# A change to a kernel

A Trainium2 kernel in Tile for eight cores. Each change is traced through the code before it is run; then its result is given, and at the end why.

## The inputs

From the reference program:

~~~python
D_MODEL = 1024
BATCH = 1
SEQ = 256
DEPTH = 2
HEAD_DIM = 64
N_HEADS = D_MODEL // HEAD_DIM
N_HEADS_A = N_HEADS // 2
N_HEADS_B = N_HEADS - N_HEADS_A
WIDTH_A = N_HEADS_A * HEAD_DIM
WIDTH_B = N_HEADS_B * HEAD_DIM
CHUNK = 128
Q_BLOCK = 128
CONV_WIDTH = 3
CONV_DIM = D_MODEL
D_FF = ((8 * D_MODEL // 3 + 127) // 128) * 128
MACARON_WEIGHT = 0.5
N_SUB = 3
N_EVEN = (DEPTH + 1) // 2
N_ODD = DEPTH // 2
EPS = 1e-6
kernel_name = "hybrid_gmlp_stickbreak_shortconv_macaron_adaln"
_drawn_inputs = setup_float32
def setup_float32(seed: int = 0) -> dict:
    key = jax.random.key(0)
    ks = jax.random.split(key, 18)
    f32 = jnp.float32
    D = D_MODEL
    def nrm(k, shape, fan_in):
        return jax.random.normal(k, shape, f32) * (fan_in ** -0.5)
    return {
        "x": jax.random.normal(ks[0], (BATCH, SEQ, D), f32),
        "c": jax.random.normal(ks[1], (BATCH, D), f32),
        "mod_w": nrm(ks[2], (DEPTH, D, 3 * N_SUB * D), D) * 0.5,
        "mod_b": 0.02 * jax.random.normal(ks[3], (DEPTH, 3 * N_SUB * D), f32),
        "norm_g": 1.0 + 0.02 * jax.random.normal(ks[4], (DEPTH, N_SUB, D), f32),
        "ffn_w_gate": nrm(ks[5], (DEPTH, 2, D, D_FF), D),
        "ffn_w_up": nrm(ks[6], (DEPTH, 2, D, D_FF), D),
        "ffn_w_down": nrm(ks[7], (DEPTH, 2, D_FF, D), D_FF),
        "hy_w_in": nrm(ks[8], (N_EVEN, D, 2 * WIDTH_A + 3 * WIDTH_B), D),
        "hy_w_out": nrm(ks[9], (N_EVEN, WIDTH_A + WIDTH_B, D), WIDTH_A + WIDTH_B),
        "gm_vnorm_g": 1.0 + 0.02 * jax.random.normal(ks[10], (N_EVEN, WIDTH_A), f32),
        "gm_w_s": nrm(ks[11], (N_EVEN, N_HEADS_A, CHUNK, CHUNK), CHUNK),
        "gm_b_s": 1.0 + 0.02 * jax.random.normal(ks[12], (N_EVEN, N_HEADS_A, CHUNK), f32),
        "sc_w_in": nrm(ks[13], (N_ODD, D, 3 * CONV_DIM), D),
        "sc_conv_w": nrm(ks[14], (N_ODD, CONV_WIDTH, CONV_DIM), CONV_WIDTH),
        "sc_w_out": nrm(ks[15], (N_ODD, CONV_DIM, D), CONV_DIM),
        "final_norm_g": 1.0 + 0.02 * jax.random.normal(ks[16], (D,), f32),
    }
def setup_float32(seed=0):
    import zlib
    import numpy as np
    out = dict(_drawn_inputs(seed))
    spreads = {}
    factors = {'norm_g': 3.909, 'gm_vnorm_g': 8.0, 'gm_b_s': 8.0, 'final_norm_g': 2.86}
    for name, (base, spread) in spreads.items():
        noise = np.random.default_rng([zlib.crc32(name.encode()), seed]).standard_normal(out[name].shape)
        drawn = base * np.exp(spread * noise) if base else spread * noise
        out[name] = __import__('jax').numpy.asarray(drawn.astype(out[name].dtype))
    for name, factor in factors.items():
        out[name] = (out[name] * factor).astype(out[name].dtype)
    return out
def setup_inputs():
    return {k: jnp.asarray(v).astype(jnp.bfloat16) for k, v in setup_float32(0).items()}
~~~

## The kernel

This version passes the check below.

~~~python
import ml_dtypes
import concourse.bass as bass
from concourse import mybir
AX = ("core_a", "core_b", "hbm")
BF = mybir.dt.bfloat16
F32 = mybir.dt.float32
I32 = mybir.dt.int32
ACTF = mybir.ActivationFunctionType
ALU = mybir.AluOpType
EPS = 1e-6
RT2 = 0.7071067811865476
RC, RB, RD = 0.375520930155361, -3.3344021456118926, 4.997370068788901
def input_shard_spec():
    return {
        "c": (None, AX),
        "mod_w": (None, AX, None),
        "ffn_w_gate": (None, None, None, AX),
        "ffn_w_up": (None, None, None, AX),
        "ffn_w_down": (None, None, AX, None),
        "gm_vnorm_g": (None, AX),
        "gm_w_s": (None, AX, None, None),
        "gm_b_s": (None, AX, None),
        "sc_conv_w": (None, None, AX),
        "sc_w_out": (None, AX, None),
    }
NP = 2
PT = 256 // NP
TO = PT // 8
NE = PT + TO
FF = 352
CH = [(0, 128), (128, 128), (256, 96)]
GROUPS = [list(range(8))]
WARM0 = 22
FREE = 10
LATE = 26
def kernel(tc, ins, outs):
    nc = tc.nc
    with (
        tc.manual_schedule(),
        tc.sbuf_pool(name="w", bufs=1) as wp,
        tc.sbuf_pool(name="work", bufs=2) as sp,
        tc.psum_pool(name="ps", bufs=1) as pp,
    ):
        build(tc, nc, ins, outs, wp, sp, pp)
def build(tc, nc, ins, outs, wp, sp, pp):
    out = outs[0]
    DMA = mybir.DependencyInfo(mybir.DependencyClass.Sync, mybir.DependencyReason.DATA)
    FW = [(wp.tile([128, 8, FF], BF, name=f"wg{n}"), wp.tile([128, 8, FF], BF, name=f"wu{n}"),
           wp.tile([128, 3, 1024], BF, name=f"wd{n}")) for n in range(3)]
    FW.append(FW[0])
    hq = wp.tile([128, 8, 128], BF, name="hq")
    hk = wp.tile([128, 8, 128], BF, name="hk")
    hv = wp.tile([128, 8, 128], BF, name="hv")
    ho = wp.tile([128, 1024], BF, name="ho")
    scw = wp.tile([128, 3, 8, 128], BF, name="scw")
    sco = wp.tile([128, 1024], BF, name="sco")
    wsr = wp.tile([128, 128], BF, name="wsr")
    gcol = wp.tile([128, 1], BF, name="gcol")
    bsr = wp.tile([1, 128], BF, name="bsr")
    idg = wp.tile([128, 192], BF, name="idg")
    cw = wp.tile([128, 3], BF, name="cw")
    vec0 = wp.tile([72, 128], BF, name="vec0")
    vec1 = wp.tile([72, 128], BF, name="vec1")
    vecn = wp.tile([56, 128], BF, name="vecn")
    csb = wp.tile([128, 1], BF, name="csb")
    xs = wp.tile([128, 2, 1024], BF, name="xs")
    xo = wp.tile([TO, NP, 1024], BF, name="xo")
    loads = []
    issued = []
    hold = []
    P = {}
    def dma(o, i):
        d = nc.sync.dma_start(out=o, in_=i)
        gates = [hold.pop()] if hold else []
        if len(issued) >= FREE:
            gates.append(issued[-(3 if len(issued) < LATE else 2)])
        for g in gates:
            tc.add_manual_dep(d.ins, g.ins.name, DMA, reason="pace loads")
        issued.append(d)
        return d
    def need(key):
        while any(k == key for k, _ in loads):
            loads.pop(0)[1]()
    def q(key, f):
        loads.append((key, f))
    modw_tiles = {}
    def load_mod(l, parts):
        for part in parts:
            def f(part=part):
                t = sp.tile([128, 1024], BF, name="modw", bufs=5)
                modw_tiles[l, part] = t
                dma(t[:], ins["mod_w"][l, :, part * 1024:(part + 1) * 1024])
            q(f"m{l}{part}", f)
    def load_gu(n, between=None):
        l, s = divmod(n, 2)
        g, u, _ = FW[n]
        for h in range(2):
            if h and between is not None:
                between(1)
            for nm, t in (("ffn_w_gate", g), ("ffn_w_up", u)):
                q(f"gu{n}", lambda nm=nm, t=t, h=h: dma(
                    t[:, h * 4:(h + 1) * 4, :],
                    ins[nm][l, s, h * 512:(h + 1) * 512, :].rearrange("(k p) f -> p k f", p=128)))
    def load_d(n):
        l, s = divmod(n, 2)
        d = FW[n][2]
        for k in range(2):
            q(f"d{n}", lambda k=k: dma(d[:, k, :], ins["ffn_w_down"][l, s, k * 128:k * 128 + 128, :]))
        q(f"d{n}", lambda: dma(d[0:96, 2, :], ins["ffn_w_down"][l, s, 256:352, :]))
    def load_hy():
        W = ins["hy_w_in"][0, :, :].rearrange("(k p) f -> p k f", p=128)
        for t, c0, base in ((hq, 0, 1024), (hk, 0, 1536), (hq, 64, 0), (hv, 0, 2048), (hv, 64, 512)):
            q("hy", lambda t=t, c0=c0, base=base: dma(t[:, :, c0:c0 + 64], W[:, :, bass.ds(P["id"] * 64 + base, 64)]))
    def load_ho():
        q("ho", lambda: dma(ho[64:128, :], ins["hy_w_out"][0, bass.ds(P["id"] * 64, 64), :]))
        q("ho", lambda: dma(ho[0:64, :], ins["hy_w_out"][0, bass.ds(P["id"] * 64 + 512, 64), :]))
    def load_sc():
        W = ins["sc_w_in"][0, :, :].rearrange("(k p) f -> p k f", p=128)
        for g in (1, 2, 0):
            for h in range(2):
                q("sc", lambda g=g, h=h: dma(scw[:, g, h * 4:h * 4 + 4, :], W[:, h * 4:h * 4 + 4, bass.ds(P["id"] * 128 + g * 1024, 128)]))
        q("sc", lambda: dma(cw[:], ins["sc_conv_w"][0, :, :].rearrange("j p -> p j")))
        q("so", lambda: dma(sco[:], ins["sc_w_out"][0, :, :]))
    def load_x(j):
        q(f"x{j}", lambda: dma(xs[:, j, :], ins["x"][0, j * 128:(j + 1) * 128, :]))
    load_mod(0, [0, 1])
    load_x(0)
    load_gu(0, load_x)
    load_mod(0, [2])
    load_d(0)
    load_mod(0, [3, 4])
    load_hy()
    load_mod(0, [5])
    load_ho()
    load_mod(0, [6, 7, 8])
    load_gu(1)
    load_d(1)
    load_mod(1, range(6))
    load_gu(2)
    load_d(2)
    load_sc()
    load_mod(1, [6, 7, 8])
    load_gu(3)
    load_d(3)
    nc.scalar.dma_start(out=csb[:], in_=ins["c"][0:1, :].rearrange("a p -> p a"))
    nc.scalar.preload_act_table(ACTF.Silu)
    need("x0")
    nc.sync.dma_start(out=vec0[:], in_=ins["mod_b"][0:1, :].rearrange("a (r p) -> (a r) p", p=128))
    nc.sync.dma_start(out=vecn[0:48, :], in_=ins["norm_g"][:, :, :].flatten().rearrange("(r p) -> r p", p=128))
    nc.sync.dma_start(out=vecn[48:56, :], in_=ins["final_norm_g"][:].rearrange("(r p) -> r p", p=128))
    for _ in range(1):
        loads.pop(0)[1]()
    ident = wp.tile([128, 128], BF, name="ident")
    ones = wp.tile([128, 128], BF, name="ones")
    epsr = wp.tile([128, TO], BF, name="epsr")
    maskb = wp.tile([128, 256], F32, name="maskb")
    mincl = wp.tile([128, 128], F32, name="mincl")
    nc.gpsimd.memset(ident[:], 1.0)
    nc.gpsimd.affine_select(out=ident[:], in_=ident[:], compare_op=ALU.is_equal, fill=0.0, base=0,
                            pattern=[[-1, 128]], channel_multiplier=1)
    nc.vector.memset(ones[:], 1.0)
    hi = float(ml_dtypes.bfloat16(1024 * EPS / 128))
    nc.vector.memset(epsr[:], hi)
    nc.vector.memset(epsr[0:1, :], hi + (1024 * EPS - 128 * hi))
    nc.vector.memset(hk[:, :, 64:128], 0.0)
    NS = 6
    hrt = {(i, X): wp.tile([128, 8 + (X == 0), 8, TO], BF, name=f"hr{i}_{X}") for i in range(1, NS) for X in range(NP)}
    h0 = [wp.tile([128, 8, NE if X == 0 else PT], BF, name=f"h0_{X}") for X in range(NP)]
    rrt = {(i, X): wp.tile([128, 8 + (X == 0), TO], F32, name=f"rr{i}_{X}") for i in range(NS) for X in range(NP)}
    arecv = {(i, X): wp.tile([128, 8, 8, TO], BF, name=f"ar{i}_{X}") for i in range(NS) for X in range(NP)}
    MG = [(0, [0, 1]), (0, [2]), (0, [3, 4]), (0, [5]), (0, [6, 7, 8]), (1, [0, 1, 2]), (1, [3, 4, 5]), (1, [6, 7, 8])]
    mrecv = [wp.tile([128, 8, 8 * len(g)], F32, name=f"mr{j}") for j, (_, g) in enumerate(MG)]
    fin = [wp.tile([PT, 1024], BF, name=f"fin{X}") for X in range(NP)]
    finr = [wp.tile([PT, 1], F32, name=f"finr{X}") for X in range(NP)]
    xpt = [pp.tile([128, 8, TO], F32, name=f"xp{X}") for X in range(NP)]
    xp = [t[:] for t in xpt]
    shared = [t[:, 0:8] for t in (*hrt.values(), *(rrt[k] for k in hrt))] + [t[:] for t in (*arecv.values(), *mrecv, *fin, *finr)]
    with tc.collective(replica_groups=GROUPS, shared_outs=shared, sems=len(shared)) as cc:
        sems = list(cc.sems)
        def allgather(dst, src, pat):
            r = sems.pop(0)
            inc = cc.remote_dma_broadcast_einops(dst, src, remote_sem=r, repeat=pat)
            cc.wait_inc(r, inc, acquire=[dst])
        def alltoall(dst, src):
            r = sems.pop(0)
            inc = cc.remote_dma_broadcast_einops(
                dst[:].rearrange("p s k t -> p s (k t)"), src[:].rearrange("p s k t -> p s (k t)"),
                remote_sem=r, rearrange="R p S f -> S p R f")
            cc.wait_inc(r, inc, acquire=[dst[:]])
        def rsq(x, shape, tag, y, col=False):
            a = sp.tile(shape, F32, name=f"rs_a{tag}")
            v = nc.vector
            v.tensor_scalar(out=y.bitcast(I32), in0=x.bitcast(I32), scalar1=-0.5, scalar2=1597463007.0, op0=ALU.mult, op1=ALU.add)
            yield
            if col:
                v.tensor_scalar(out=a[:], in0=y, scalar1=y, scalar2=x, op0=ALU.mult, op1=ALU.mult)
                yield
                v.tensor_scalar(out=a[:], in0=a[:], scalar1=RB, scalar2=a[:], op0=ALU.add, op1=ALU.mult)
                yield
                v.tensor_scalar(out=y, in0=a[:], scalar1=RD, scalar2=y, op0=ALU.add, op1=ALU.mult)
            else:
                v.tensor_tensor(out=a[:], in0=y, in1=y, op=ALU.mult)
                yield
                v.tensor_tensor(out=a[:], in0=a[:], in1=x, op=ALU.mult)
                yield
                v.scalar_tensor_tensor(out=a[:], in0=a[:], scalar=RB, in1=a[:], op0=ALU.add, op1=ALU.mult)
                yield
                tip[0] = v.scalar_tensor_tensor(out=y, in0=a[:], scalar=RD, in1=y, op0=ALU.add, op1=ALU.mult)
        tip = [None]
        def drain(g):
            for _ in g:
                pass
        def steps(g, n):
            for _ in range(n):
                next(g, None)
        M = [wp.tile([128, 72], F32, name=f"M{l}") for l in range(2)]
        GS = [wp.tile([128, 24], F32, name=f"GS{l}") for l in range(2)]
        GT = [wp.tile([128, 24], F32, name=f"GT{l}") for l in range(2)]
        MB = [wp.tile([128, 72], F32, name=f"MB{l}") for l in range(2)]
        NG = wp.tile([128, 56], F32, name="NG")
        cond = wp.tile([128, 1], BF, name="cond")
        nc.scalar.activation(cond[:], csb[:], ACTF.Silu)
        def gtile():
            return pp.tile([128, 3, NE], F32, name="g", tag="g", bufs=5)
        def vec_t(dst, src, n, scale):
            p = pp.tile([128, 128], F32, name="s", tag="s")
            nc.tensor.matmul(p[:, 0:n], src[0:n, :], ident[0:n, 0:n], start=True, stop=True)
            nc.scalar.activation(dst[:, 0:n], p[:, 0:n], ACTF.Copy, scale=scale)
        def mod_send(j, g=False):
            l, parts = MG[j]
            n = 8 * len(parts)
            p = gtile()[:, 0, :] if g else pp.tile([128, 128], F32, name="s", tag="s")[:]
            for a, part in enumerate(parts):
                need(f"m{l}{part}")
                w = modw_tiles[l, part]
                for kt in range(8):
                    m = nc.tensor.matmul(p[:, a * 8 + kt:a * 8 + kt + 1], w[:, kt * 128:(kt + 1) * 128], cond[:], start=True, stop=True)
                    if j == 0 and a == 1 and kt == 2:
                        hold.append(m)
            s = wp.tile([128, n], F32, name=f"ms{j}")
            e = nc.scalar.activation(s[:], p[:, 0:n], ACTF.Copy)
            allgather(mrecv[j][:], s[:], "R p n -> S p R n")
            return e
        def mod_recv(j):
            l, parts = MG[j]
            c0, n = parts[0] * 8, 8 * len(parts)
            t = sp.tile([128, 32], F32, name="modsum")
            nc.vector.tensor_reduce(out=t[:, 0:n], in_=mrecv[j][:].rearrange("p r n -> p n r"), axis=mybir.AxisListType.X, op=ALU.add)
            nc.vector.tensor_tensor(out=M[l][:, c0:c0 + n], in0=t[:, 0:n], in1=MB[l][:, c0:c0 + n], op=ALU.add)
            for part in parts:
                s, kind = divmod(part, 3)
                m = M[l][:, part * 8:(part + 1) * 8]
                i = l * 3 + s
                if kind == 0:
                    if i == 1:
                        nc.vector.tensor_copy(hrt[i, 0][:, 8, :, 0:2], m.unsqueeze(2).to_broadcast([128, 8, 2]))
                    else:
                        nc.vector.tensor_copy(hrt[i, 0][:, 8, :, 0] if i else h0[0][:, :, PT], m)
                elif kind == 1:
                    nc.vector.scalar_tensor_tensor(out=GS[l][:, s * 8:s * 8 + 8], in0=m, scalar=1.0,
                                                   in1=NG[:, i * 8:i * 8 + 8], op0=ALU.add, op1=ALU.mult)
                else:
                    nc.vector.tensor_scalar(out=GT[l][:, s * 8:s * 8 + 8], in0=m, scalar1=(1.0 if s == 1 else 0.5), scalar2=None, op0=ALU.mult)
        def warm(n):
            p = gtile()
            for _ in range(n):
                nc.tensor.matmul(p[:, 0, 0:128], ones[:], ones[:], start=True, stop=True)
        warm(WARM0)
        mod_send(0)
        need("gu0")
        P["id"] = nc.sync.partition_id()
        for j in range(NP):
            dma(xo[:, j, :], ins["x"][0, bass.ds(P["id"] * TO + j * PT, TO), :])
        nc.sync.dma_start(out=gcol[64:128, :], in_=ins["gm_vnorm_g"][0:1, :].rearrange("a p -> p a"))
        nc.sync.dma_start(out=bsr[:], in_=ins["gm_b_s"][0, 0:1, :])
        nc.sync.dma_start(out=vec1[:], in_=ins["mod_b"][1:2, :].rearrange("a (r p) -> (a r) p", p=128))
        need("m02")
        nc.sync.dma_start(out=wsr[:], in_=ins["gm_w_s"][0, 0, :, :])
        need("hy")
        warm(4)
        vec_t(MB[0], vec0, 72, 1.0)
        vec_t(NG, vecn, 56, 32.0 * RC)
        xT = [None] * 4
        sq0 = [sp.tile([128, 8, 128], BF, name=f"sq0{j}", bufs=1) for j in range(2)]
        nc.vector.memset(h0[0][:, :, PT:NE], 0.0)
        nc.vector.memset(rrt[0, 0][:, 8, :], 1.0)
        def xpose(j):
            for hf in range(2):
                xT[j * 2 + hf] = p = pp.tile([128, 4, 128], F32, name="g", tag="g", bufs=5)
                for k4 in range(4):
                    kt = hf * 4 + k4
                    nc.tensor.matmul(p[:, k4, :], xs[:, j, kt * 128:(kt + 1) * 128], ident[:], start=True, stop=True)
            for hf in range(2):
                nc.scalar.activation(sq0[j][:, hf * 4:hf * 4 + 4, :], xT[j * 2 + hf][:], ACTF.Square)
        def scale0(j):
            for hf in range(2):
                g = GS[0][:, hf * 4:hf * 4 + 4].unsqueeze(2).to_broadcast([128, 4, 128])
                nc.vector.tensor_tensor(out=h0[j][:, hf * 4:hf * 4 + 4, 0:128], in0=xT[j * 2 + hf][:], in1=g, op=ALU.mult)
        xpose(0)
        mod_recv(0)
        scale0(0)
        warm(8)
        def stat0(j):
            p = pp.tile([128, 128], F32, name="s", tag="s")[:]
            nc.tensor.matmul(p, ones[:], epsr[:].unsqueeze(1).to_broadcast([128, 8, TO]), start=True, stop=False)
            for kt in range(8):
                nc.tensor.matmul(p, ones[:], sq0[j][:, kt, :], start=False, stop=(kt == 7))
            return rsq(p, [128, 128], "0", rrt[0, j][:, 0:8, :].rearrange("p s t -> p (s t)"))
        drain(stat0(0))
        for i in range(1, NS):
            nc.gpsimd.memset(hrt[i, 0][:, 8, :, :], 0.0)
            nc.gpsimd.memset(rrt[i, 0][:, 8, :], 1.0)
        nc.gpsimd.memset(rrt[1, 0][:, 8, 1:2], RT2)
        nc.gpsimd.memset(maskb[:], 0.0)
        nc.gpsimd.affine_select(out=maskb[:, 128:256], in_=maskb[:, 128:256], compare_op=ALU.is_gt, fill=-30000.0, base=0,
                                pattern=[[-1, 128]], channel_multiplier=1)
        nc.gpsimd.memset(mincl[:], 1.0)
        nc.gpsimd.affine_select(out=mincl[:], in_=mincl[:], compare_op=ALU.is_ge, fill=0.0, base=0,
                                pattern=[[1, 128]], channel_multiplier=-1)
        def ncol(i, X):
            return NE if X == 0 else PT
        def hrhs(i, X, kt):
            return h0[X][:, kt, :] if i == 0 else hrt[i, X][:, :, kt, :]
        def rrow(i, X, a=None):
            r = rrt[i, X][:].rearrange("p s t -> p (s t)")
            return r if a is None else r.unsqueeze(1).to_broadcast([128, a, ncol(i, X)])
        def outproj(i, X, parts, stat=None, early=5):
            l, s = divmod(i, 3)
            snd = sp.tile([128, 8, 8, TO], BF, name="snd", bufs=2)
            nw = iter(())
            np_ = min(len(parts), 3)
            grp = ((0, 3), (3, 3), (6, 2))
            ps = [pp.tile([128, dn, PT], F32, name="g", tag="g", bufs=5) for _, dn in grp]
            def mm(gi, aa):
                d0, dn = grp[gi]
                for k4 in range(dn):
                    for a in aa:
                        w, r = parts[a]
                        nc.tensor.matmul(ps[gi][:, k4, :], w(d0 + k4), r, start=(a == 0 and k4 == 0), stop=(a == np_ - 1),
                                         skip_group_check=True)
            first, last = (range(np_ - 1), range(np_ - 1, np_)) if np_ > 1 else (range(1), None)
            for gi in range(3):
                mm(gi, first)
                if gi == 1 and stat is not None:
                    nw = stat()
            steps(nw, early)
            for gi, (d0, dn) in enumerate(grp):
                if last is not None:
                    mm(gi, last)
                if gi == 0:
                    for k4 in range(dn):
                        nc.scalar.activation(snd[:, :, k4, :], ps[0][:, k4, :].rearrange("p (s t) -> p s t", s=8), ACTF.Copy,
                                             scale=GT[l][:, s * 8 + k4:s * 8 + k4 + 1])
                else:
                    g = GT[l][:, s * 8 + d0:s * 8 + d0 + dn].unsqueeze(1).unsqueeze(3).to_broadcast([128, 8, dn, TO])
                    tip[0] = nc.vector.tensor_tensor(out=snd[:, :, d0:d0 + dn, :], in0=ps[gi][:].rearrange("p k (s t) -> p s k t", s=8),
                                            in1=g, op=ALU.mult)
            alltoall(arecv[i, X], snd)
            drain(nw)
        def red(i, X, nl=1):
            for s in range(8):
                nc.tensor.matmul(xp[X].rearrange("p k t -> p (k t)"), ident[:],
                                 arecv[i, X][:, s, :, :].rearrange("p k t -> p (k t)"),
                                 start=False, stop=(s == 7), skip_group_check=True)
            hb = sp.tile([128, 8, TO], BF, name="hb")
            if i < 5:
                l, s = divmod(i + 1, 3)
                g = GS[l][:, s * 8:s * 8 + 8]
            else:
                g = NG[:, 48:56]
            tip[0] = nc.vector.tensor_tensor(out=hb[:], in0=xp[X], in1=g.unsqueeze(2).to_broadcast([128, 8, TO]), op=ALU.mult)
            sq = sp.tile([128, 8, TO], BF, name="sq")
            e = nc.scalar.activation(sq[:], xp[X], ACTF.Square)
            if i < 5:
                allgather(hrt[i + 1, X][:, 0:8].rearrange("p s k t -> p s (k t)"), hb[:].rearrange("p k t -> p (k t)"),
                          "R p f -> S p R f")
            return sq, hb, e
        def stat(i, X, sq, e, nl=0):
            p = pp.tile([128, 128], F32, name="s", tag="s")
            st = p[:, 0:TO]
            nc.tensor.matmul(st, ones[:], epsr[:], start=True, stop=False)
            for kt in range(8):
                nc.tensor.matmul(st, ones[:], sq[:, kt, :], start=False, stop=(kt == 7))
            y = sp.tile([128, TO], F32, name="rs_y")
            def gen():
                yield from rsq(st, [128, TO], "n", y[:])
                allgather(rrt[i, X][:, 0:8], y[:], "R p t -> S p R t")
            return gen()
        tA = {}
        def ffn_in(n, i, X, hook, mid=None, at=None):
            need(f"gu{n}")
            wg, wu, wd = FW[n]
            act = sp.tile([128, 3, PT], BF, name="act")
            N = ncol(i, X)
            ps = [gtile() for _ in CH]
            ts = [None] * 3
            sgs = [None] * 3
            def mm(c, a, kts, merged):
                c0, cn = CH[c]
                w = (wg, wu)[a]
                for kt in kts:
                    nc.tensor.matmul(ps[c][0:cn, a, 0:N], w[:, kt, c0:c0 + cn], hrhs(i, X, kt),
                                     start=(kt == 0 and not (merged and a)), stop=(kt == 7), skip_group_check=merged)
            def ev1(c):
                cn = CH[c][1]
                ts[c] = t = sp.tile([128, 2, NE], F32, name=f"t{c}_{X}", bufs=1)
                if X == 0:
                    tA[c] = t
                nc.vector.tensor_tensor(out=t[0:cn, :, 0:N], in0=ps[c][0:cn, 0:2, 0:N], in1=rrow(i, X, 2)[0:cn], op=ALU.mult)
                sgs[c] = sp.tile([128, PT], F32, name="sg", bufs=3)
                return nc.scalar.activation(sgs[c][0:cn, :], t[0:cn, 0, 0:PT], ACTF.Silu, bias=tA[c][0:cn, 0, PT:PT + 1])
            def ev2(c):
                cn = CH[c][1]
                nc.vector.scalar_tensor_tensor(out=act[0:cn, c, :], in0=ts[c][0:cn, 1, 0:PT], scalar=tA[c][0:cn, 1, PT:PT + 1],
                                               in1=sgs[c][0:cn, :], op0=ALU.add, op1=ALU.mult)
            first = i == 0 and X == 0
            if first:
                for c in range(3):
                    mm(c, 0, range(4), True)
                mid()
                for a, k in ((1, range(4)), (0, range(4, 8))):
                    for c in range(3):
                        mm(c, a, k, True)
                g = stat0(1)
            for c in range(3):
                if first:
                    mm(c, 1, range(4, 8), True)
                else:
                    mm(c, 0, range(8), False)
                    mm(c, 1, range(8), False)
                e = ev1(c)
                if c == 0:
                    e0 = e
                if c:
                    ev2(c - 1)
                if c == at and not first:
                    mid()
            hook()
            ev2(2)
            if first:
                drain(g)
            need(f"d{n}")
            return [(lambda dt, c=c, cn=cn: wd[0:cn, c, dt * 128:(dt + 1) * 128], act[0:cn, c, :])
                    for c, (c0, cn) in enumerate(CH)] + [e0]
        qT = wp.tile([128, 256], BF, name="qT")
        kT = wp.tile([128, 256], BF, name="kT")
        va = wp.tile([128, 2, 128], BF, name="va")
        wcT = wp.tile([128, 128], BF, name="wcT")
        nc.gpsimd.memset(qT[:], 0.0)
        def hy_prep():
            p = gtile()
            nc.tensor.matmul(p[:, 0, 0:128], wsr[:], ident[:], start=True, stop=True)
            nc.vector.tensor_tensor(out=wcT[:], in0=p[:, 0, 0:128], in1=mincl[:], op=ALU.mult)
            gcf = wp.tile([128, 1], F32, name="gcf")
            nc.gpsimd.memset(idg[:], 0.0)
            nc.gpsimd.tensor_copy(gcf[64:128, :], gcol[64:128, :])
            nc.gpsimd.tensor_copy(idg[:, 0:128], ident[:])
            nc.gpsimd.tensor_scalar(out=idg[64:128, 128:192], in0=ident[64:128, 64:128], scalar1=gcf[64:128, :], scalar2=None, op0=ALU.mult)
        class Hy:
            def __init__(self, i, X):
                self.i, self.X, self.N = i, X, ncol(i, X)
                self.tk = slice(X * 128, X * 128 + 128)
                self.t = sp.tile([128, 3, NE], F32, name=f"th{X}", bufs=1)
                if X == 0:
                    tA["h"] = self.t
                self.b = tA["h"]
                self.nS = X + 1
                self.L = self.nS * 128
            def m(self, j):
                if j == 2:
                    p = self.p2 = gtile()
                else:
                    if j == 0:
                        self.p = gtile()
                    p = self.p
                for kt in range(8):
                    nc.tensor.matmul(p[:, j, 0:self.N], (hq, hk, hv)[j][:, kt, :], hrhs(self.i, self.X, kt), start=(kt == 0), stop=(kt == 7))
            def ev_v(self):
                t, b, N = self.t, self.b, self.N
                nc.vector.tensor_tensor(out=t[:, 2, 0:N], in0=self.p2[:, 2, 0:N], in1=rrow(self.i, self.X), op=ALU.mult)
                self.uv = sp.tile([128, 2, PT], F32, name="uv")
                self.er = sp.tile([128, 2, PT], F32, name="er")
                self.vT = sp.tile([128, PT], BF, name="vT")
                nc.scalar.activation(self.er[64:128, 0, :], t[64:128, 2, 0:PT], ACTF.Erf, scale=RT2, bias=b[64:128, 2, PT + 1:PT + 2])
                nc.gpsimd.tensor_scalar(out=self.uv[64:128, 0, :], in0=t[64:128, 2, 0:PT], scalar1=b[64:128, 2, PT:PT + 1], scalar2=None, op0=ALU.add)
                nc.gpsimd.tensor_scalar(out=self.vT[0:64, :], in0=t[0:64, 2, 0:PT], scalar1=b[0:64, 2, PT:PT + 1], scalar2=None, op0=ALU.add)
            def ev_qk(self):
                t, b, N, X = self.t, self.b, self.N, self.X
                nc.vector.tensor_tensor(out=t[:, 0:2, 0:N], in0=self.p[:, 0:2, 0:N], in1=rrow(self.i, X, 2), op=ALU.mult)
                nc.scalar.activation(kT[:, self.tk], t[:, 1, 0:PT], ACTF.Identity, bias=b[:, 1, PT:PT + 1])
                nc.vector.tensor_scalar(out=qT[0:64, self.tk], in0=t[0:64, 0, 0:PT], scalar1=b[0:64, 0, PT:PT + 1], scalar2=0.125,
                                        op0=ALU.add, op1=ALU.mult)
                nc.gpsimd.tensor_scalar(out=self.uv[64:128, 1, :], in0=t[64:128, 0, 0:PT], scalar1=b[64:128, 0, PT:PT + 1], scalar2=0.5,
                                        op0=ALU.add, op1=ALU.mult)
            def gv(self):
                nc.vector.scalar_tensor_tensor(out=self.vT[64:128, :], in0=self.er[64:128, 0, :], scalar=1.0, in1=self.uv[64:128, 0, :],
                                               op0=ALU.add, op1=ALU.mult)
            def z(self):
                L = self.L
                zz = pp.tile([128, 4, 128], F32, name="g", tag="g", bufs=5)
                z = zz[:].rearrange("p a b -> p (a b)")
                nc.tensor.matmul(z[:, 0:L], qT[:, self.tk], kT[:, 0:L], start=True, stop=True)
                self.zm = sp.tile([128, 256], F32, name="zm")
                nc.vector.tensor_tensor(out=self.zm[:, 0:L], in0=z[:, 0:L], in1=maskb[:, 256 - L:256], op=ALU.add)
                self.an = sp.tile([128, 256], F32, name="an")
                self.sg = sp.tile([128, 256], F32, name="sgz")
                nc.scalar.activation(self.an[:, 0:L], self.zm[:, 0:L], ACTF.Sigmoid, scale=-1.0)
            def sgz(self):
                nc.scalar.activation(self.sg[:, 0:self.L], self.zm[:, 0:self.L], ACTF.Sigmoid)
            def tv(self):
                q = pp.tile([128, 4, 128], F32, name="g", tag="g", bufs=5)
                self.pq = q[:].rearrange("p a b -> p (a b)")
                nc.tensor.matmul(self.pq[:, 0:192], self.vT[:], idg[:], start=True, stop=True)
                self.vss = sp.tile([128, 1], F32, name="vss")
                vj = sp.tile([128, 64], F32, name="vj")
                nc.scalar.activation(vj[:], self.pq[:, 64:128], ACTF.Square, accum_out=self.vss[:])
            def scan(self):
                L, an = self.L, self.an
                pr = sp.tile([128, 256], F32, name="pr")
                nc.gpsimd.memset(pr[:, L - 1:L], 1.0)
                nc.vector.tensor_tensor_scan(out=pr[:, 0:L - 1][:, ::-1], data0=an[:, 1:L][:, ::-1], data1=an[:, 1:L][:, ::-1],
                                             initial=1.0, op0=ALU.mult, op1=ALU.bypass)
                self.pr = pr
            def norm(self):
                v = self.vss
                nc.vector.tensor_scalar(out=v[:], in0=v[:], scalar1=4 * 64 * EPS, scalar2=None, op0=ALU.add)
                self.rv = sp.tile([128, 1], F32, name="rv")
                return rsq(v[:], [128, 1], "v", self.rv[:], col=True)
            def eu(self):
                nc.scalar.activation(self.er[64:128, 1, :], self.t[64:128, 0, 0:PT], ACTF.Erf, scale=RT2, bias=self.b[64:128, 0, PT + 1:PT + 2])
            def wt(self):
                L, nS = self.L, self.nS
                w = sp.tile([128, 256], BF, name="wat")
                nc.vector.tensor_tensor(out=w[:, 0:L], in0=self.pr[:, 0:L], in1=self.sg[:, 0:L], op=ALU.mult)
                pw = pp.tile([128, 4, 128], F32, name="g", tag="g", bufs=5)
                for bk in range(nS):
                    nc.tensor.matmul(pw[:, bk, :], w[:, bk * 128:(bk + 1) * 128], ident[:], start=True, stop=True)
                nc.scalar.activation(va[:, self.X, 0:64], self.pq[:, 0:64], ACTF.Copy)
                self.wT = sp.tile([128, 2, 128], BF, name="wT")
                nc.scalar.activation(self.wT[:, 0:nS, :], pw[:, 0:nS, :], ACTF.Copy)
            def vnorm(self):
                nc.vector.tensor_scalar(out=va[:, self.X, 64:128], in0=self.pq[:, 128:192], scalar1=self.rv[:], scalar2=8.0 * RC,
                                        op0=ALU.mult, op1=ALU.mult)
            def gu(self):
                self.g2 = sp.tile([128, PT], F32, name="g2")
                nc.vector.scalar_tensor_tensor(out=self.g2[64:128, :], in0=self.er[64:128, 1, :], scalar=1.0, in1=self.uv[64:128, 1, :],
                                               op0=ALU.add, op1=ALU.mult)
            def mix(self):
                nS = self.nS
                py = gtile()
                for bk in range(nS):
                    nc.tensor.matmul(py[0:64, 1, 0:128], va[:, bk, 0:64], self.wT[:, bk, :], start=(bk == 0), stop=(bk == nS - 1))
                self.y = sp.tile([128, 128], BF, name="ymix")
                nc.scalar.activation(self.y[0:64, :], py[0:64, 1, 0:128], ACTF.Copy)
                self.pm = pm = gtile()
                nc.tensor.matmul(pm[:, 2, 0:128], ones[0:1, :], bsr[:], start=True, stop=False)
                nc.tensor.matmul(pm[:, 2, 0:128], va[:, self.X, :], wcT[:], start=False, stop=True)
            def out(self):
                nc.vector.tensor_tensor(out=self.y[64:128, :], in0=self.pm[64:128, 2, 0:128], in1=self.g2[64:128, :], op=ALU.mult)
                y = self.y
                return [(lambda dt: ho[:, dt * 128:(dt + 1) * 128], y[:])]
        cx = wp.tile([128, 258], BF, name="cx")
        nc.gpsimd.memset(cx[:, 0:2], 0.0)
        cdg = wp.tile([128, 3, 128], BF, name="cdg")
        def sc_prep():
            need("sc")
            cwf = sp.tile([128, 3], F32, name="cwf")
            nc.gpsimd.tensor_copy(cwf[:], cw[:])
            for j in range(3):
                nc.gpsimd.tensor_scalar(out=cdg[:, j, :], in0=ident[:], scalar1=cwf[:, j:j + 1], scalar2=None, op0=ALU.mult)
        def sc_in(i, X, hook):
            N = ncol(i, X)
            p = gtile()
            p2 = gtile()
            t = sp.tile([128, 3, NE], F32, name=f"th{X}", bufs=1)
            if X == 0:
                tA["s"] = t
            b = tA["s"]
            for j, g in enumerate((1, 2, 0)):
                for kt in range(8):
                    nc.tensor.matmul((p2 if j == 2 else p)[:, j, 0:N], scw[:, g, kt, :], hrhs(i, X, kt), start=(kt == 0), stop=(kt == 7))
            nc.vector.tensor_tensor(out=t[:, 0:2, 0:N], in0=p[:, 0:2, 0:N], in1=rrow(i, X, 2), op=ALU.mult)
            cs = sp.tile([128, PT], F32, name="cs")
            nc.scalar.activation(cs[:], t[:, 0, 0:PT], ACTF.Identity, bias=b[:, 0, PT:PT + 1])
            nc.vector.tensor_tensor(out=t[:, 2, 0:N], in0=p2[:, 2, 0:N], in1=rrow(i, X), op=ALU.mult)
            o = 2 + X * PT
            nc.vector.scalar_tensor_tensor(out=cx[:, o:o + PT], in0=t[:, 1, 0:PT], scalar=b[:, 1, PT:PT + 1], in1=cs[:], op0=ALU.add, op1=ALU.mult)
            hook()
            pc = gtile()
            for j in range(3):
                nc.tensor.matmul(pc[:, 0, 0:PT], cdg[:, j, :], cx[:, o - 2 + j:o - 2 + j + PT], start=(j == 0), stop=(j == 2))
            y = sp.tile([128, PT], BF, name="ymix")
            nc.vector.scalar_tensor_tensor(out=y[:], in0=t[:, 2, 0:PT], scalar=b[:, 2, PT:PT + 1], in1=pc[:, 0, 0:PT], op0=ALU.add, op1=ALU.mult)
            need("so")
            return [(lambda dt: sco[:, dt * 128:(dt + 1) * 128], y[:])]
        def inproj(i, X, hook, **kw):
            if i in (0, 2, 3, 5):
                return ffn_in({0: 0, 2: 1, 3: 2, 5: 3}[i], i, X, hook, **kw)
            return sc_in(i, X, hook)
        def final(X, sq, hb):
            p0 = pp.tile([128, 128], F32, name="s", tag="s")
            st = p0[0:TO, 0:1]
            nc.tensor.matmul(st, epsr[:], ones[:, 0:1], start=True, stop=False)
            for kt in range(8):
                nc.tensor.matmul(st, sq[:, kt, :], ones[:, 0:1], start=False, stop=(kt == 7))
            fs = sp.tile([TO, 1024], BF, name="fs")
            ps = []
            for hf in range(2):
                p = pp.tile([128, 4, 128], F32, name="g", tag="g", bufs=5)
                for k4 in range(4):
                    nc.tensor.matmul(p[0:TO, k4, :], hb[:, hf * 4 + k4, :], ident[:], start=True, stop=True)
                ps.append(p)
            nc.scalar.activation(fs[:, 0:512], ps[0][0:TO, :, :].rearrange("p a b -> p (a b)"), ACTF.Copy)
            nc.vector.tensor_copy(fs[:, 512:1024], ps[1][0:TO, :, :].rearrange("p a b -> p (a b)"))
            allgather(fin[X][:], fs[:], "R t f -> S (R t) f")
            y = sp.tile([TO, 1], F32, name="rs_yf")
            drain(rsq(st, [TO, 1], "f", y[:], col=True))
            allgather(finr[X][:], y[:], "R t o -> S (R t) o")
            fo = xs[:, X, :]
            def recv():
                nc.vector.tensor_scalar(out=fo, in0=fin[X][:], scalar1=finr[X][:], scalar2=None, op0=ALU.mult)
                nc.sync.dma_start(out=out[0, X * PT:(X + 1) * PT, :], in_=fo)
            return recv
        def nohook():
            return None
        def first():
            xpose(1)
            scale0(1)
        def own():
            for X in range(NP):
                for kt in range(8):
                    nc.tensor.matmul(xp[X][:, kt, :], xo[:, X, kt * 128:(kt + 1) * 128], ident[0:TO, 0:TO],
                                     start=(kt == 0), stop=True, skip_group_check=True)
        pa = inproj(0, 0, own, mid=first)
        mod_send(1)
        need("hy")
        pb = inproj(0, 1, lambda: mod_send(2), mid=lambda: mod_recv(1), at=0)
        outproj(0, 0, pa)
        mod_recv(2)
        outproj(0, 1, pb)
        nc.scalar.preload_act_table_set("sigmoid_and_others")
        R = [None, None]
        warm(14)
        R[0] = red(0, 0)
        hold.append(tip[0])
        need("m05")
        warm(8)
        drain(stat(1, 0, R[0][0], R[0][2]))
        hold.append(tip[0])
        need("ho")
        hy_prep()
        warm(6)
        R[1] = red(0, 1)
        A, B = Hy(1, 0), Hy(1, 1)
        A.m(2)
        n = stat(1, 1, R[1][0], R[1][2])
        A.m(0)
        A.m(1)
        drain(n)
        hold.append(tip[0])
        need("gu1")
        mod_send(3)
        A.ev_v()
        A.ev_qk()
        A.gv()
        A.z()
        A.tv()
        A.sgz()
        B.m(2)
        A.eu()
        A.scan()
        n = A.norm()
        steps(n, 2)
        B.m(0)
        A.wt()
        drain(n)
        A.vnorm()
        A.gu()
        B.m(1)
        B.ev_v()
        A.mix()
        mod_send(4)
        yA = A.out()
        mod_recv(3)
        B.ev_qk()
        B.gv()
        B.z()
        B.tv()
        outproj(1, 0, yA)
        hold.append(tip[0])
        need("d1")
        B.sgz()
        B.eu()
        B.scan()
        n = B.norm()
        steps(n, 2)
        B.wt()
        drain(n)
        B.vnorm()
        mod_recv(4)
        R[0] = red(1, 0)
        B.gu()
        B.mix()
        yB = B.out()
        nc.scalar.preload_act_table(ACTF.Silu)
        outproj(1, 1, yB, lambda: stat(2, 0, R[0][0], R[0][2]), 0)
        need("so")
        warm(14)
        for i in range(2, 6):
            def hookB():
                if i > 2:
                    R[1] = red(i - 1, 1)
                if i == 2:
                    vec_t(MB[1], vec1, 72, 1.0)
                    mod_send(5, True)
                    mod_send(6, True)
                    need("d3")
                if i == 4:
                    mod_send(7, True)
                    warm(14)
            def redB():
                R[1] = red(1, 1)
            def stB():
                return stat(i, 1, R[1][0], R[1][2])
            def hookA():
                R[0] = red(i, 0)
                if i == 4:
                    warm(14)
            pa = inproj(i, 0, hookB, **({"mid": redB, "at": 1} if i == 2 else {}))
            outproj(i, 0, pa, stB)
            if i in (2, 3, 4):
                mod_recv(i + 3)
            if i == 3:
                sc_prep()
            pb = inproj(i, 1, hookA)
            outproj(i, 1, pb, (lambda: stat(i + 1, 0, R[0][0], R[0][2])) if i < 5 else None)
            if i == 4:
                warm(10)
            if i == 5:
                fA = final(0, R[0][0], R[0][1])
        sq, hb, _ = red(5, 1)
        fB = final(1, sq, hb)
        fA()
        fB()
~~~

## The check

Each version is built for the chip and then run in the instruction-level simulator with its race detector on. The run must end, and the outputs must be finite and agree with the reference within bounds. A version can fail by a data race, a semaphore race, a deadlock, NaN or inf, wrong values, a read of memory that it has not written, or a refusal by the build. The simulator fills memory that was never written with NaN and refuses most reads of bytes that still belong to an earlier tile. Tile gives a tile its slot at its first write; tiles of one tag take their slots in the order in which the code first writes them, while other ready work may be reordered; a deadlock over slots is found when the kernel is built.

## Change 1, to the kernel above

~~~diff
--- before.py
+++ after.py
@@ -134,8 +134,9 @@
     load_ho()
     load_mod(0, [6, 7, 8])
     load_gu(1)
+    load_mod(1, [0, 1, 2])
     load_d(1)
-    load_mod(1, range(6))
+    load_mod(1, [3, 4, 5])
     load_gu(2)
     load_d(2)
     load_sc()
@@ -244,23 +245,36 @@
         def mod_recv(j):
             l, parts = MG[j]
             c0, n = parts[0] * 8, 8 * len(parts)
+            v = nc.vector if j < 3 else nc.gpsimd
             t = sp.tile([128, 32], F32, name="modsum")
-            nc.vector.tensor_reduce(out=t[:, 0:n], in_=mrecv[j][:].rearrange("p r n -> p n r"), axis=mybir.AxisListType.X, op=ALU.add)
-            nc.vector.tensor_tensor(out=M[l][:, c0:c0 + n], in0=t[:, 0:n], in1=MB[l][:, c0:c0 + n], op=ALU.add)
+            m0 = M[l][:, c0:c0 + n]
+            if j < 3:
+                v.tensor_reduce(out=t[:, 0:n], in_=mrecv[j][:].rearrange("p r n -> p n r"), axis=mybir.AxisListType.X, op=ALU.add)
+                v.tensor_tensor(out=m0, in0=t[:, 0:n], in1=MB[l][:, c0:c0 + n], op=ALU.add)
+            else:
+                r = mrecv[j]
+                v.tensor_tensor(out=r[:, 0:4], in0=r[:, 0:4], in1=r[:, 4:8], op=ALU.add)
+                v.tensor_tensor(out=r[:, 0:2], in0=r[:, 0:2], in1=r[:, 2:4], op=ALU.add)
+                v.tensor_tensor(out=r[:, 0], in0=r[:, 0], in1=MB[l][:, c0:c0 + n], op=ALU.add)
+                v.tensor_tensor(out=m0, in0=r[:, 0], in1=r[:, 1], op=ALU.add)
             for part in parts:
                 s, kind = divmod(part, 3)
                 m = M[l][:, part * 8:(part + 1) * 8]
                 i = l * 3 + s
                 if kind == 0:
                     if i == 1:
-                        nc.vector.tensor_copy(hrt[i, 0][:, 8, :, 0:2], m.unsqueeze(2).to_broadcast([128, 8, 2]))
+                        v.tensor_copy(hrt[i, 0][:, 8, :, 0:2], m.unsqueeze(2).to_broadcast([128, 8, 2]))
                     else:
-                        nc.vector.tensor_copy(hrt[i, 0][:, 8, :, 0] if i else h0[0][:, :, PT], m)
+                        v.tensor_copy(hrt[i, 0][:, 8, :, 0] if i else h0[0][:, :, PT], m)
                 elif kind == 1:
-                    nc.vector.scalar_tensor_tensor(out=GS[l][:, s * 8:s * 8 + 8], in0=m, scalar=1.0,
-                                                   in1=NG[:, i * 8:i * 8 + 8], op0=ALU.add, op1=ALU.mult)
+                    g, ng = GS[l][:, s * 8:s * 8 + 8], NG[:, i * 8:i * 8 + 8]
+                    if j < 3:
+                        v.scalar_tensor_tensor(out=g, in0=m, scalar=1.0, in1=ng, op0=ALU.add, op1=ALU.mult)
+                    else:
+                        v.tensor_tensor(out=g, in0=m, in1=ng, op=ALU.mult)
+                        v.tensor_tensor(out=g, in0=g, in1=ng, op=ALU.add)
                 else:
-                    nc.vector.tensor_scalar(out=GT[l][:, s * 8:s * 8 + 8], in0=m, scalar1=(1.0 if s == 1 else 0.5), scalar2=None, op0=ALU.mult)
+                    v.tensor_scalar(out=GT[l][:, s * 8:s * 8 + 8], in0=m, scalar1=(1.0 if s == 1 else 0.5), scalar2=None, op0=ALU.mult)
         def warm(n):
             p = gtile()
             for _ in range(n):
@@ -324,7 +338,7 @@
         def rrow(i, X, a=None):
             r = rrt[i, X][:].rearrange("p s t -> p (s t)")
             return r if a is None else r.unsqueeze(1).to_broadcast([128, a, ncol(i, X)])
-        def outproj(i, X, parts, stat=None, early=5):
+        def outproj(i, X, parts, stat=None, split=False):
             l, s = divmod(i, 3)
             snd = sp.tile([128, 8, 8, TO], BF, name="snd", bufs=2)
             nw = iter(())
@@ -338,15 +352,8 @@
                         w, r = parts[a]
                         nc.tensor.matmul(ps[gi][:, k4, :], w(d0 + k4), r, start=(a == 0 and k4 == 0), stop=(a == np_ - 1),
                                          skip_group_check=True)
-            first, last = (range(np_ - 1), range(np_ - 1, np_)) if np_ > 1 else (range(1), None)
-            for gi in range(3):
-                mm(gi, first)
-                if gi == 1 and stat is not None:
-                    nw = stat()
-            steps(nw, early)
-            for gi, (d0, dn) in enumerate(grp):
-                if last is not None:
-                    mm(gi, last)
+            def evac(gi):
+                d0, dn = grp[gi]
                 if gi == 0:
                     for k4 in range(dn):
                         nc.scalar.activation(snd[:, :, k4, :], ps[0][:, k4, :].rearrange("p (s t) -> p s t", s=8), ACTF.Copy,
@@ -354,7 +361,23 @@
                 else:
                     g = GT[l][:, s * 8 + d0:s * 8 + d0 + dn].unsqueeze(1).unsqueeze(3).to_broadcast([128, 8, dn, TO])
                     tip[0] = nc.vector.tensor_tensor(out=snd[:, :, d0:d0 + dn, :], in0=ps[gi][:].rearrange("p k (s t) -> p s k t", s=8),
-                                            in1=g, op=ALU.mult)
+                                                     in1=g, op=ALU.mult)
+            if np_ == 1:
+                for gi in range(3):
+                    mm(gi, range(1))
+                def rest():
+                    for gi in range(3):
+                        evac(gi)
+                    alltoall(arecv[i, X], snd)
+                return rest if split else rest()
+            for gi in range(3):
+                mm(gi, range(np_ - 1))
+                if gi == 1 and stat is not None:
+                    nw = stat()
+            steps(nw, 5)
+            for gi in range(3):
+                mm(gi, range(np_ - 1, np_))
+                evac(gi)
             alltoall(arecv[i, X], snd)
             drain(nw)
         def red(i, X, nl=1):
@@ -447,15 +470,15 @@
         va = wp.tile([128, 2, 128], BF, name="va")
         wcT = wp.tile([128, 128], BF, name="wcT")
         nc.gpsimd.memset(qT[:], 0.0)
+        gcf = wp.tile([128, 1], F32, name="gcf")
+        nc.gpsimd.memset(idg[:], 0.0)
+        nc.gpsimd.tensor_copy(idg[:, 0:128], ident[:])
+        nc.gpsimd.tensor_copy(gcf[64:128, :], gcol[64:128, :])
+        nc.gpsimd.tensor_scalar(out=idg[64:128, 128:192], in0=ident[64:128, 64:128], scalar1=gcf[64:128, :], scalar2=None, op0=ALU.mult)
         def hy_prep():
             p = gtile()
             nc.tensor.matmul(p[:, 0, 0:128], wsr[:], ident[:], start=True, stop=True)
             nc.vector.tensor_tensor(out=wcT[:], in0=p[:, 0, 0:128], in1=mincl[:], op=ALU.mult)
-            gcf = wp.tile([128, 1], F32, name="gcf")
-            nc.gpsimd.memset(idg[:], 0.0)
-            nc.gpsimd.tensor_copy(gcf[64:128, :], gcol[64:128, :])
-            nc.gpsimd.tensor_copy(idg[:, 0:128], ident[:])
-            nc.gpsimd.tensor_scalar(out=idg[64:128, 128:192], in0=ident[64:128, 64:128], scalar1=gcf[64:128, :], scalar2=None, op0=ALU.mult)
         class Hy:
             def __init__(self, i, X):
                 self.i, self.X, self.N = i, X, ncol(i, X)
@@ -478,22 +501,21 @@
             def ev_v(self):
                 t, b, N = self.t, self.b, self.N
                 nc.vector.tensor_tensor(out=t[:, 2, 0:N], in0=self.p2[:, 2, 0:N], in1=rrow(self.i, self.X), op=ALU.mult)
-                self.uv = sp.tile([128, 2, PT], F32, name="uv")
+                self.uv = sp.tile([128, PT], F32, name="uv")
                 self.er = sp.tile([128, 2, PT], F32, name="er")
                 self.vT = sp.tile([128, PT], BF, name="vT")
                 nc.scalar.activation(self.er[64:128, 0, :], t[64:128, 2, 0:PT], ACTF.Erf, scale=RT2, bias=b[64:128, 2, PT + 1:PT + 2])
-                nc.gpsimd.tensor_scalar(out=self.uv[64:128, 0, :], in0=t[64:128, 2, 0:PT], scalar1=b[64:128, 2, PT:PT + 1], scalar2=None, op0=ALU.add)
-                nc.gpsimd.tensor_scalar(out=self.vT[0:64, :], in0=t[0:64, 2, 0:PT], scalar1=b[0:64, 2, PT:PT + 1], scalar2=None, op0=ALU.add)
+                nc.scalar.activation(self.vT[:], t[:, 2, 0:PT], ACTF.Identity, bias=b[:, 2, PT:PT + 1])
             def ev_qk(self):
                 t, b, N, X = self.t, self.b, self.N, self.X
                 nc.vector.tensor_tensor(out=t[:, 0:2, 0:N], in0=self.p[:, 0:2, 0:N], in1=rrow(self.i, X, 2), op=ALU.mult)
                 nc.scalar.activation(kT[:, self.tk], t[:, 1, 0:PT], ACTF.Identity, bias=b[:, 1, PT:PT + 1])
                 nc.vector.tensor_scalar(out=qT[0:64, self.tk], in0=t[0:64, 0, 0:PT], scalar1=b[0:64, 0, PT:PT + 1], scalar2=0.125,
                                         op0=ALU.add, op1=ALU.mult)
-                nc.gpsimd.tensor_scalar(out=self.uv[64:128, 1, :], in0=t[64:128, 0, 0:PT], scalar1=b[64:128, 0, PT:PT + 1], scalar2=0.5,
+                nc.gpsimd.tensor_scalar(out=self.uv[64:128, :], in0=t[64:128, 0, 0:PT], scalar1=b[64:128, 0, PT:PT + 1], scalar2=0.5,
                                         op0=ALU.add, op1=ALU.mult)
             def gv(self):
-                nc.vector.scalar_tensor_tensor(out=self.vT[64:128, :], in0=self.er[64:128, 0, :], scalar=1.0, in1=self.uv[64:128, 0, :],
+                nc.vector.scalar_tensor_tensor(out=self.vT[64:128, :], in0=self.er[64:128, 0, :], scalar=1.0, in1=self.vT[64:128, :],
                                                op0=ALU.add, op1=ALU.mult)
             def z(self):
                 L = self.L
@@ -543,7 +565,7 @@
                                         op0=ALU.mult, op1=ALU.mult)
             def gu(self):
                 self.g2 = sp.tile([128, PT], F32, name="g2")
-                nc.vector.scalar_tensor_tensor(out=self.g2[64:128, :], in0=self.er[64:128, 1, :], scalar=1.0, in1=self.uv[64:128, 1, :],
+                nc.vector.scalar_tensor_tensor(out=self.g2[64:128, :], in0=self.er[64:128, 1, :], scalar=1.0, in1=self.uv[64:128, :],
                                                op0=ALU.add, op1=ALU.mult)
             def mix(self):
                 nS = self.nS
@@ -632,7 +654,7 @@
                     nc.tensor.matmul(xp[X][:, kt, :], xo[:, X, kt * 128:(kt + 1) * 128], ident[0:TO, 0:TO],
                                      start=(kt == 0), stop=True, skip_group_check=True)
         pa = inproj(0, 0, own, mid=first)
-        mod_send(1)
+        mod_send(1, True)
         need("hy")
         pb = inproj(0, 1, lambda: mod_send(2), mid=lambda: mod_recv(1), at=0)
         outproj(0, 0, pa)
@@ -649,6 +671,7 @@
         hold.append(tip[0])
         need("ho")
         hy_prep()
+        vec_t(MB[1], vec1, 72, 1.0)
         warm(6)
         R[1] = red(0, 1)
         A, B = Hy(1, 0), Hy(1, 1)
@@ -656,44 +679,46 @@
         n = stat(1, 1, R[1][0], R[1][2])
         A.m(0)
         A.m(1)
+        mod_send(3, True)
+        A.ev_v()
+        A.ev_qk()
+        A.gv()
+        steps(n, 3)
+        A.z()
+        A.tv()
+        A.sgz()
         drain(n)
         hold.append(tip[0])
         need("gu1")
-        mod_send(3)
-        A.ev_v()
-        A.ev_qk()
-        A.gv()
-        A.z()
-        A.tv()
-        A.sgz()
+        need("m12")
         B.m(2)
         A.eu()
         A.scan()
         n = A.norm()
-        steps(n, 2)
+        steps(n, 1)
         B.m(0)
+        B.m(1)
         A.wt()
         drain(n)
         A.vnorm()
+        mod_recv(3)
         A.gu()
-        B.m(1)
+        A.mix()
+        yA = A.out()
         B.ev_v()
-        A.mix()
-        mod_send(4)
-        yA = A.out()
-        mod_recv(3)
         B.ev_qk()
         B.gv()
+        ev = outproj(1, 0, yA, split=True)
+        mod_send(4)
         B.z()
         B.tv()
-        outproj(1, 0, yA)
+        ev()
         hold.append(tip[0])
-        need("d1")
         B.sgz()
         B.eu()
         B.scan()
         n = B.norm()
-        steps(n, 2)
+        steps(n, 1)
         B.wt()
         drain(n)
         B.vnorm()
@@ -702,18 +727,20 @@
         B.gu()
         B.mix()
         yB = B.out()
+        n = stat(2, 0, R[0][0], R[0][2])
         nc.scalar.preload_act_table(ACTF.Silu)
-        outproj(1, 1, yB, lambda: stat(2, 0, R[0][0], R[0][2]), 0)
-        need("so")
+        ev = outproj(1, 1, yB, split=True)
+        drain(n)
+        hold.append(tip[0])
+        need("d1")
+        ev()
         warm(14)
         for i in range(2, 6):
             def hookB():
                 if i > 2:
                     R[1] = red(i - 1, 1)
                 if i == 2:
-                    vec_t(MB[1], vec1, 72, 1.0)
                     mod_send(5, True)
-                    mod_send(6, True)
                     need("d3")
                 if i == 4:
                     mod_send(7, True)
@@ -724,6 +751,8 @@
                 return stat(i, 1, R[1][0], R[1][2])
             def hookA():
                 R[0] = red(i, 0)
+                if i == 2:
+                    mod_send(6, True)
                 if i == 4:
                     warm(14)
             pa = inproj(i, 0, hookB, **({"mid": redB, "at": 1} if i == 2 else {}))
~~~

### Trace

1. Hunks in order.
 - Load queue: layer-1 parts 0–2 move ahead of `load_d(1)` (tag `modw`, 5 slots).
 - `mod_recv`: for j >= 3 the work moves to GpSimd and adds in place in `mrecv[j]`.
 - `outproj`: `early` goes and `split` arrives. `evac` is factored out, and `np_ == 1` gets its own branch.
 - `hy_prep`: the `idg`/`gcf` setup is hoisted.
 - `Hy`: `uv` loses one plane, and `vT` is written whole by ScalarE.
 - `mod_send(1)` and `mod_send(3)` move to tag `g`. `vec_t(MB[1])` moves earlier.
 - The Hy sequence is reordered, with split outprojs. `need("so")` is removed, and `need("m12")` is added.
 - `mod_send(6, True)` moves from `hookB` to `hookA` at i = 2.

2. `modw` slots. Does a load wait on a reader that cannot run?
 - Allocation order: layer-0 parts 0–8 are tiles 0–8, and layer-1 parts 0–8 are tiles 9–17. Tile k reuses the slot of tile k−5.
 - `need("m12")` issues tiles 9, 10 and 11. Tiles 4 and 5 are read by `mod_send(2)` and `mod_send(3)`, both earlier. Tile 6 is read by `mod_send(4)`, which comes later in the code.
 - The load of tile 11 therefore waits on the sync queue for `mod_send(4)`. Its own inputs m06–m08 were queued before gu1, so they sit ahead of tile 11 and PE reaches it.
 - At i = 2, `need("d3")` issues tiles 12–17. Tile 14 needs tile 9, which `mod_send(5)` reads just before. Tile 17 needs tile 12, which `mod_send(6)` reads in the later `hookA`.
 - Only local loads are printed behind tile 17: gu3 and d3, first used at i = 5. The queue that carries `remote_dma_broadcast_einops` is not shown, so no cycle can be claimed from the printed lines.

3. GpSimd arithmetic in `mod_recv`.
 - `r[:, 0:4] += r[:, 4:8]`, then `r[:, 0:2] += r[:, 2:4]`, then r0 += MB, then m0 = r0 + r1. That is the sum of eight ranks plus the bias.
 - `g = m*ng; g = g + ng` equals (1 + m)·ng.
 - Every operand is SBUF, which matters because the Trainium skill's PSUM page says GpSimd cannot reach PSUM.
 - The local write into `mrecv` follows `cc.wait_inc(..., acquire=[dst])`, and each `mrecv` is sent once. This closes.

4. `MB[1]` is first read by `mod_recv(5)` at i = 2. The moved `vec_t` after `hy_prep` writes it, and `vec1` is loaded near the start. It uses `s` after `stat(1, 0)` has been drained. Closed.

5. Hoisted `idg`. Are `gcol` and `ident` written first? The `gcol` DMA stands right after the `xo` loads, above the hoisted lines, and `ident` is built near the top. Both writes precede the reads.

6. `vT` rewrite. `vT[:]` gets t plus b column PT on all 128 rows, and `gv` then multiplies rows 64–127 in place by er + 1. `uv` as `[128, PT]` is now written only by `ev_qk` and read only by `gu`. Rounding v to bf16 before the product is a small change.

7. PSUM slots in tag `g` over the Hy part, 5 banks.
 - At A.mix: B.p2 and B.p are still unread, since `B.ev_v` comes later. pw is read in `wt` and pq in `vnorm`, both emitted earlier. py and pm therefore find slots.
 - Split outproj(1, 0): three `ps`, then B.zz and B.pq make five. Earlier tiles all have readers emitted before, and `ev()` frees three before `B.wt` asks for one.
 - Tag `s`: `stat(1, 1)` holds its bank through `steps(n, 3)`, and its last PSUM read is the third rsq op. `mod_send(3, True)` uses `g`, so nothing asks for `s` between.

8. `outproj` branches. Which calls take `np_ == 1`, and is `stat` run there?
 - `np_ = min(len(parts), 3)`. FFN returns three pairs plus e0, so `np_` = 3. `Hy.out` returns one pair. `sc_in` also returns a one-element list, `[(lambda dt: sco[...], y[:])]`.
 - `inproj` sends i = 2, 3 and 5 to `ffn_in` and i = 4 to `sc_in`, so both outprojs of i = 4 have `np_` = 1.
 - The new branch runs `mm` three times, defines `rest`, and executes `return rest if split else rest()`. `nw = stat()` occurs only below that return.
 - Formerly the common loop ran `if gi == 1 and stat is not None: nw = stat()` for any `np_`, and `steps(nw, early)` or the final `drain(nw)` finished it.
 - For Hy the author moved the work out: `n = stat(2, 0, ...)` with `drain(n)`, and no stat argument. For i = 4 the calls remain `outproj(i, 0, pa, stB)` and `outproj(i, 1, pb, (lambda: stat(i + 1, 0, ...)))`.

9. Following the lost calls.
 - i = 2: `outproj(2, 0, pa, stB)` has `np_` = 3, so stat(2, 1) runs. `outproj(2, 1)` runs stat(3, 0).
 - i = 3: stat(3, 1) and stat(4, 0) both run, so `rrt[4, 0]` is filled.
 - i = 4, X = 0: `hookB` does `R[1] = red(3, 1)`, then `outproj(4, 0, pa, stB)` drops stat(4, 1). The only writer of `rrt[4, 1]` is `allgather(rrt[i, X][:, 0:8], y[:], ...)` in that generator.
 - Could a memset cover it? `nc.gpsimd.memset(rrt[i, 0][:, 8, :], 1.0)` touches only X = 0, plane 8. `rrt[4, 1]` has shape [128, 8, 16] and has no writer at all.
 - i = 4, X = 1: `sc_in(4, 1)` executes `tensor_tensor(out=t[:, 0:2, 0:N], in0=p..., in1=rrow(i, X, 2))`, which reads all 8×16 columns of `rrt[4, 1]`.
 - i = 5, X = 0: stat(5, 0) is dropped too. Planes 0–7 of `rrt[5, 0]` are unwritten when `ev1` reads them.

10. Does listing `rrt` in `shared_outs` count as data? It only declares the receive buffers, and no core sends into these two, since all eight run the same code. The bytes are never written.

11. Weighing. The `modw` waits of step 2 depend on an unseen queue. The missing statistic is certain on every schedule: a Vector instruction at i = 4, X = 1 reads a tile with no writer, and i = 5 repeats it. The forecast is a read of never-written memory. If that read went through, NaN would follow from the same fault.

Verdict before the run: it reads memory that it has not written, or goes out of bounds (chance of passing: 3 in 100).

### Result

The version read memory that it had not written, or went out of bounds.

~~~text
concourse.bass_interp.WorkerFailure: Worker process crashed during simulation: 1 (exit code 1), 2 (exit code 1), 3 (exit code 1), 5 (exit code 1), 6 (exit code 1), 8 (exit code 1)
Worker 1 raised RuntimeError: Attempt to read data for sbuf tensor rr4_1_174 (id: 60) accessed memory that's uninitialized
(The other workers' errors are in this exception's `raised`, and on stderr.)
~~~

## Trying a fix

Steps 8 and 9 found this: worker 1's rr4_1_174 is `rrt[4, 1]`, whose only writer was stat(4, 1), dropped by the early return. Running `stat` inside the `np_ == 1` branch also restores stat(5, 0), the same slip for `rrt[5, 0]`.

~~~diff
--- before.py
+++ after.py
@@ -366,4 +366,7 @@
                 for gi in range(3):
                     mm(gi, range(1))
+                    if gi == 1 and stat is not None:
+                        nw = stat()
+                drain(nw)
                 def rest():
                     for gi in range(3):
~~~

Both lost statistics now run at i = 4, in the order the passing kernel used: two groups of matmuls, the statistic, the third group, five Vector operations and the send, then evacuation. The Hy calls pass no `stat` and drain an empty iterator. The PSUM demand returns to one `s` bank beside three `g` banks. The remaining risk is a race or a value error from the GpSimd and reordering hunks that the stop hid. Chance of passing: 85 in 100.

The patched version passed the check.

The run confirms that both statistics were all that stood between this version and a pass; the patched version was not run on a chip. The patch cures the fault: each discarded callback again computes and sends its values. It gives up no part of the change and no overlap, since the earlier default `early=5` also finished the statistic before evacuation. The split calls pass no `stat`, so the printed code shows no other place to mend.

## Why change 1 failed

The rule that decides the case is that a Vector instruction's read of an SBUF tile needs a write of the same bytes first; it comes from the message, and the missing writer comes from the code. Before change 1, one loop in `outproj` ran `if gi == 1 and stat is not None: nw = stat()` for every `np_`, which protected the one-part calls of i = 4. On a chip (not run) the code likewise leaves the scale unwritten, so the results would be scaled by stale bytes.

The trace in hindsight. Steps 8 and 9 decided it and hold: the early return for `np_` = 1, then the search for any other writer.

Step 2's "Only local loads" passes over the two output stores of `final`, which also go on `nc.sync` behind tile 17; they change nothing there.

Step 2 left open which queue carries the broadcasts. The patched version keeps those loads and passed, so no slot cycle is there when the kernel is built and no deadlock in the simulator.

To carry over. When a shared helper gains an early-return branch, list every caller that takes it and check that each callback argument, here `stat`, is still called there, above all where it holds the only write of a buffer read later.
